# A change to a kernel

A Trainium2 kernel in raw Bass. Each change is traced through the code before it is run; then its result is given, and at the end why.

## The inputs

From the reference program:

~~~python
D_MODEL = 2048
BATCH = 1
SEQ = 256
DEPTH = 2
D_MIX = D_MODEL
RET_HEADS = 4
RET_DIM = D_MIX // 4
RET_HEAD_DIM = RET_DIM // RET_HEADS
RET_CHUNK = 128
ROPE_BASE = 10000.0
HG_HEADS = 4
HG_DIM = D_MIX // 4
HG_HEAD_DIM = HG_DIM // HG_HEADS
HG_CHUNK = 64
M_DIM = D_MIX - RET_DIM - HG_DIM
M_HEAD_DIM = 64
M_HEADS = M_DIM // M_HEAD_DIM
M_GROUPS = 2
M_STATE = 128
M_CONV = 4
M_CHUNK = 128
M_CONV_DIM = M_DIM + 2 * M_GROUPS * M_STATE
D_FF = 4 * D_MODEL
DEEPNORM_ALPHA = (2 * DEPTH) ** 0.25
DEEPNORM_BETA = (8 * DEPTH) ** -0.25
LN_EPS = 1e-5
RMS_EPS = 1e-6
N_ADA = 6
IN_SPLITS = (RET_DIM, RET_DIM, RET_DIM, RET_DIM,
             HG_DIM, HG_DIM, HG_DIM, HG_DIM,
             M_DIM, M_CONV_DIM, M_HEADS)
IN_COLS = 4 * RET_DIM + 4 * HG_DIM + M_DIM + M_CONV_DIM + M_HEADS
kernel_name = "hymba_style_ret_hgrn2_ssd_deepnorm_adaln"
_drawn_inputs = setup_inputs
def setup_inputs(seed: int = 0) -> dict:
    key = jax.random.key(seed)
    ks = jax.random.split(key, 20)
    f32 = jnp.float32
    nrm = lambda k, shp, s: jax.random.normal(k, shp, f32) * s
    dt0 = jnp.exp(jax.random.uniform(ks[12], (DEPTH, M_HEADS), f32, math.log(1e-3), math.log(1e-1)))
    return {
        "x": nrm(ks[0], (BATCH, SEQ, D_MODEL), 1.0),
        "c": nrm(ks[1], (BATCH, D_MODEL), 1.0),
        "positions": jnp.tile(jnp.arange(SEQ, dtype=jnp.int32)[None], (BATCH, 1)),
        "lb_logits": nrm(ks[2], (DEPTH, HG_DIM), 0.1),
        "w_in": nrm(ks[3], (DEPTH, D_MODEL, IN_COLS), D_MODEL ** -0.5),
        "w_out": nrm(ks[4], (DEPTH, D_MIX, D_MODEL), D_MIX ** -0.5 * DEEPNORM_BETA),
        "w_ada": nrm(ks[5], (DEPTH, D_MODEL, N_ADA * D_MODEL), 0.3 * D_MODEL ** -0.5),
        "b_ada": nrm(ks[6], (DEPTH, N_ADA * D_MODEL), 0.02),
        "ln_g": 1.0 + nrm(ks[7], (DEPTH, 2, D_MODEL), 0.02),
        "ln_b": nrm(ks[8], (DEPTH, 2, D_MODEL), 0.02),
        "hg_norm_w": 1.0 + nrm(ks[9], (DEPTH, HG_DIM), 0.02),
        "m_conv_w": nrm(ks[10], (DEPTH, M_CONV, M_CONV_DIM), M_CONV ** -0.5),
        "m_conv_b": nrm(ks[11], (DEPTH, M_CONV_DIM), 0.02),
        "m_dt_bias": dt0 + jnp.log(-jnp.expm1(-dt0)),
        "m_a_log": jnp.log(jax.random.uniform(ks[13], (DEPTH, M_HEADS), f32, 1.0, 16.0)),
        "m_d": 1.0 + nrm(ks[14], (DEPTH, M_HEADS), 0.02),
        "m_norm_w": 1.0 + nrm(ks[15], (DEPTH, M_DIM), 0.02),
        "w1": nrm(ks[16], (DEPTH, D_MODEL, D_FF), D_MODEL ** -0.5),
        "w2": nrm(ks[17], (DEPTH, D_FF, D_MODEL), D_FF ** -0.5 * DEEPNORM_BETA),
    }
def setup_inputs(seed=0):
    import zlib
    import numpy as np
    out = dict(_drawn_inputs(seed))
    spreads = {}
    factors = {'lb_logits': 5.962, 'hg_norm_w': 8.0, 'm_conv_b': 5.687, 'm_d': 8.0, 'm_norm_w': 7.327}
    for name, (base, spread) in spreads.items():
        noise = np.random.default_rng([zlib.crc32(name.encode()), seed]).standard_normal(out[name].shape)
        drawn = base * np.exp(spread * noise) if base else spread * noise
        out[name] = __import__('jax').numpy.asarray(drawn.astype(out[name].dtype))
    for name, factor in factors.items():
        out[name] = (out[name] * factor).astype(out[name].dtype)
    return out
~~~

## The kernel

This version passes the check below. Parts that the changes do not touch are left out, as marked.

~~~python
import math
from contextlib import ExitStack
import numpy as np
import concourse.bass as bass
from concourse import mybir
ALU = mybir.AluOpType
ACT = mybir.ActivationFunctionType
AX = mybir.AxisListType
F32 = mybir.dt.float32
F32R = mybir.dt.float32r
BF16 = mybir.dt.bfloat16
I32 = mybir.dt.int32
ds = bass.ds
P = 128
D = 2048
SEQ = 256
DEPTH = 2
KT = D // P
DFF = 4 * D
# ... lines 20 to 26 stand in the diff
NUNIT = NPASS * KT
FF0 = 9
TAIL, LAST_TAIL = 4, 6
H_AT = {0: 0, 1: 1, 2: 2, 4: 3, 6: 4, 8: 5, 10: 6, 12: 7}
# ... lines 31 to 33 left out
ALPHA = (2 * DEPTH) ** 0.25
# ... lines 35 to 50 stand in the diff
C1 = 6.28125
# ... lines 52 to 54 left out
K_ID, K_TRI, K_DG = 0, 128, 128 + 384
K_KEEP = K_DG + 1024
K_ML = K_KEEP
K_LM, K_FREQ = K_ML + 9 * 128, K_ML + 9 * 128 + 1024
K_ALL = K_FREQ + 64
T_C, T_HGW, T_CB, T_MNW, T_CW, T_LB, T_LNG, T_LNB = 192, 208, 216, 240, 256, 352, 360, 408
def constants():
# ... lines 62 to 78 left out
    for h in range(4):
        lg = float(np.float32(math.log(1.0 - 2.0 ** (-5 - h))))
        k[:, K_DG + h * SEQ:K_DG + (h + 1) * SEQ] = np.where(i >= t, np.exp(lg * np.maximum(i - t, 0)), 0.0) * P ** -0.5
    expo = np.linspace(0.0, 1.0, 64, dtype=np.float32)
# ... lines 83 to 89 stand in the diff
            size = int(np.prod(shape[1:])) * (2 if dt == BF16 else 4)
            if at is None:
                at = place["at"]
                place["at"] += (size + 31) // 32 * 32
            t = nc.alloc_sbuf_tensor_at(name, shape, dt, offset=at)
            return t
# ... lines 96 to 101 stand in the diff
        T2h = sb("T2h", [P, KT, SEQ], F32R)
# ... lines 103 to 105 left out
        RAW = sb("RAW", [P, RAW_SLOTS, UW])
# ... lines 107 to 109 left out
        ACC = sb("ACC", [P, UW])
        K = sb("K", [P, K_KEEP])
        MLR = sb("MLR", [P, 9 * P], F32R)
        LM = sb("LM", [P, 8 * P], BF16)
        COS = sb("COS", [P, 2, 64])
        SIN = sb("SIN", [P, 2, 64])
        PT = sb("PT", [P, 456])
        ADA = sb("ADA", [P, DEPTH * 96])
        CT = sb("CT", [P, KT])
# ... lines 119 to 123 left out
        SC = sb("SC", [P, 2, KT])
        SH = sb("SH", [P, 2, KT])
# ... lines 126 to 142 left out
        SSQ = sb("SSQ", [P, 8])
        DTC = sb("DTC", [P, 2, 2, 16])
# ... lines 145 to 152 left out
        def W(name, kb, shape, dt=F32):
            return sb(name, shape, dt, at=w_at + kb * KB)
# ... lines 155 to 193 left out
        TX = W("TX", 0, [P, 4, SEQ])
# ... lines 195 to 198 left out
        GB = W("GB", 16, [P, D])
# ... lines 200 to 207 stand in the diff
        FREQ = W("FREQ", 12, [P, 64])
        POSI = sb("POSI", [P, 2], I32, at=w_at + 13 * KB)
        POSF = W("POSF", 14, [P, 2])
        ANG = W("ANG", 16, [P, 2, 64])
        RND = W("RND", 17, [P, 2, 64])
        S2 = W("S2", 18, [P, 2, 64])
        E16 = W("E16", 19, [P, KT])
        LX = W("LX", 20, [P, 8])
        LMX = W("LMX", 21, [P, 4])
        AL = W("AL", 22, [16, DEPTH])
        PS = ctx.enter_context(nc.psum_tensor("PS", [P, 8, 512], F32))
        PB = [PS[:, i, :] for i in range(8)]
        class Signal:
            def __init__(self, name, per=0, first=0):
                self.sem = ctx.enter_context(nc.semaphore(name))
# ... lines 223 to 250 stand in the diff
        rs_in = Signal("rs_in", 5)
# ... lines 252 to 259 left out
        hg_logT = Signal("hg_logT", 1)
        hg_log = Signal("hg_log", 1)
        hg_lo = Signal("hg_lo", 1)
# ... lines 263 to 321 left out
        pro_in = Signal("pro_in")
        pro_x = Signal("pro_x")
        pro_T = Signal("pro_T")
        pro_pt = Signal("pro_pt")
        pro_act = Signal("pro_act")
        pro_c = Signal("pro_c")
        pro_cT = Signal("pro_cT")
        pro_k = Signal("pro_k")
        pro_lm = Signal("pro_lm")
        pro_dve = Signal("pro_dve")
# ... lines 332 to 340 left out
        w_in_r = w_in.rearrange("l k n -> (l k) n")
        w_out_r = w_out.rearrange("l k n -> (l k) n")
        w_ada_r = w_ada.rearrange("l k n -> (l k) n")
# ... lines 344 to 350 left out
        ones = K[:, K_TRI + P:K_TRI + P + 1]
# ... lines 352 to 366 left out
        def work(p, b):
            return PB[4 * (1 - p % 2) + b]
        def split_unit(g, m):
            return m < 2 * KT and (g > 0 or m >= KT)
        def ff_pass(g, m):
            if split_unit(g, m):
                return 10 + m // 8
# ... lines 374 to 383 stand in the diff
            return (a - 64) % ADR_SLOTS
# ... lines 385 to 395 stand in the diff
            before = sum(u <= n for u in BY_POOL[layer])
            if by_pool(layer, n):
                return lo_pool.sem, lo_pool.at(layer, before)
            return lo_done.sem, lo_done.at(layer, n + 1 - before)
# ... lines 400 to 406 stand in the diff
            return width(n // KT) if n < FF0 * KT else UW
# ... lines 408 to 411 left out
        def _(sp):
            def ada_load(a):
                q, k = divmod(a, 16)
                if a >= 64 + ADR_SLOTS:
                    sp.wait_ge(ada_mac.sem, ada_added(a - ADR_SLOTS))
                row, col = ADA_SEQ[q] // 12 * D + k * P, ADA_SEQ[q] % 12 * UW
                sp.dma_start(ADR[:, adr_slot(a), :], w_ada_r[row:row + P, col:col + UW]
# ... lines 419 to 443 stand in the diff
                            src = w_out_r[ds(layer * D + OUT_ORDER[kt] * P, P), (p - 7) * UW:(p - 6) * UW]
# ... lines 445 to 461 left out
            for i in range(8):
                r, ch = divmod(i, 4)
                sp.wait_ge(x_out.sem, i + 1)
                cols = slice(ch * 512, (ch + 1) * 512)
                sp.dma_start(out_r[:, r, cols], X[:, r, cols]).then_inc(out_done.sem, 16)
            sp.wait_ge(out_done.sem, 16 * 8)
        @block.gpsimd
        def _(pool):
            link = Order(pool, order["pool"])
            pool.memset(EPS[:, :], LN_EPS)
# ... lines 472 to 485 stand in the diff
                    pool.wait_ge(gated.sem, gated.at(layer, k + b + 1))
                    xc = X[:, r, col:col + 512]
                    pool.tensor_tensor(xc, xc, Y4[:, b, :], ALU.add).then_inc(x_add.sem, 1)
# ... lines 489 to 546 left out
        def _(act):
# ... lines 548 to 565 left out
            for dst, src in ((CS[:, :], c.rearrange("b (t p) -> (b t) p", p=P)), (K[:, 0:P], consts[:, 0:P])):
# ... lines 567 to 572 stand in the diff
                act.dma_start(dst, src, allow_slow_non_contiguous=True).then_inc(pro_in.sem, 16)
            act.wait_ge(pro_T.sem, 1)
# ... lines 575 to 585 stand in the diff
                act.wait_ge(unit_done.sem, unit_done.at(layer, n + 1) - W_SLOTS)
                act.activation(WH[:, wh_slot(layer, n), 0:w], RAW[:, k, 0:w], ACT.Copy).then_inc(hi_done.sem, 1)
            def t_out(tt_, src, k, dst, hi_sig, scale, bias):
                for j in range(2):
# ... lines 590 to 593 left out
                    act.activation(dst[:, j, :], cols, ACT.Identity, bias=b, scale=s).then_inc(hi_sig.sem, 1)
            def h_tiles(layer, s, b):
                if b == 0:
                    act.wait_ge(cols_set.sem, cols_set.at(layer, s + 1))
                if b == 0:
                    act.wait_ge(xT_first.sem, xT_first.at(layer, s + 1))
                for j in range(2):
                    if b or j:
                        act.wait_ge(xT.sem, xT.at(layer, 8 * s + b + 1))
                    kt = 2 * b + j
                    cols = x_bank(layer, s, kt)[:, j * SEQ:(j + 1) * SEQ]
                    bias, scale = SH[:, s, kt:kt + 1], SC[:, s, kt:kt + 1]
# ... lines 606 to 611 stand in the diff
                act.wait_ge(t2_T.sem, t2_T.at(layer, which))
# ... lines 613 to 633 left out
            def layer_norm(layer, s, n):
# ... lines 635 to 641 left out
                if 2 * layer + s + 1 < 2 * DEPTH:
# ... lines 643 to 649 stand in the diff
# ... lines 650 to 673 left out
            def conv_tap3(layer, p, src, dst, first, count):
                act.wait_ge(set_free.sem, set_free.at(layer, p + 1))
                for j in range(count):
                    t = first + j
                    act.activation(dst[:, j, :], src[:, j, :], ACT.Identity, bias=cCB[:, t:t + 1],
                                   scale=cCW[:, 3, t:t + 1]).then_inc(cv_in.sem, 1)
            def hg_out(layer, i, p):
# ... lines 681 to 683 left out
# ... lines 684 to 717 stand in the diff
# ... lines 718 to 842 left out
        def _(dve):
            link = Order(dve, order["dve"])
            tt, ts, stt = dve.tensor_tensor, dve.tensor_scalar, dve.scalar_tensor_tensor
            def ada_mul(a):
                q, k = divmod(a, 16)
# ... lines 848 to 854 stand in the diff
                    ins = stt(ACC[:, :], w, CT[:, k:k + 1], ACC[:, :], ALU.mult, ALU.add)
                ins.then_inc(ada_mac.sem, 1)
            def ada_out(sum_count, col, bank_ap):
                dve.wait_ge(ada_sum.sem, sum_count)
# ... lines 859 to 865 stand in the diff
                    ins = stt(gb, work(p, 2 + h)[:, :], 1.0, gb, ALU.add, ALU.add)
                ins.then_inc(ada_cols.sem, 1)
            def conditioning_out(q, p, b):
# ... lines 869 to 882 stand in the diff
                dve.tensor_copy(cMNW[:, :], PT[:, ds(layer * 8 + T_MNW, 8)])
                dve.tensor_copy(cCW[:, :, :], PT[:, ds(layer * 48 + T_CW, 48)])
                dve.tensor_copy(cLB[:, :], LBT[:, ds(layer * 4, 4)])
                dve.tensor_copy(cOML[:, :], OML[:, ds(layer * 4, 4)])
                dve.tensor_copy(cMD[:, :], MD[:, ds(layer * 16, 16)])
                dve.tensor_copy(cDTB[:, :], DTB[:, ds(layer, 1)])
                dve.tensor_copy(cNA[:, :], NA[:, ds(layer, 1)])
            def tables():
# ... lines 891 to 904 left out
                ts(ANG[:, :, :], ANG[:, :, :], 3.1415925, -3.1415925, ALU.min, ALU.max).then_inc(pro_dve.sem, 1)
            def tables_end():
                dve.wait_ge(pro_act.sem, 5)
                ts(NA[:, :], AL[:, :], -1.0, None, ALU.mult)
                link(tt(LMX[:, :], LX[:, 0:4], LX[:, 4:8], ALU.add))
                link(dve.reciprocal(LMX[:, :], LMX[:, :]))
                dve.memset(LBT[:, 0:4], 0.0)
                link(tt(LBT[:, 4:8], LX[:, 4:8], LMX[:, :], ALU.mult))
# ... lines 913 to 944 stand in the diff
                tt(WL[:, k, 0:w], RAW[:, k, 0:w], WH[:, wh_slot(layer, n), 0:w].bitcast(F32),
                   ALU.subtract).then_inc(lo_done.sem, 1)
# ... lines 947 to 949 left out
            def h_lo(layer, s, b):
                for kt in (2 * b, 2 * b + 1):
                    t_lo(TX, hT_tx, hT_tx.at(layer, 16 * s + kt + 1), kt, HTh[:, kt, :], HTl[:, kt, :], hT_ready)
# ... lines 953 to 1094 left out
            def sub_layer_cols(layer, s):
                a0, li = layer * 96 + 48 * s, 2 * layer + s - 1
                dve.wait_ge(ada_cols.sem, cols_at(layer, 3 + 6 * s))
                sc, sh, shift = SC[:, s, :], SH[:, s, :], ADA[:, ds(a0, 16)]
                if li < 0:
                    ts(sc, ADA[:, ds(a0 + 16, 16)], 1.0, None, ALU.add)
                    dve.tensor_copy(sh, shift).then_inc(cols_set.sem, 1)
                else:
                    link(ts(sc, ADA[:, ds(a0 + 16, 16)], 1.0, None, ALU.add))
                    link(tt(sh, sc, PT[:, T_LNB + 16 * li:T_LNB + 16 * li + 16], ALU.mult))
                    tt(sh, sh, shift, ALU.add)
                    tt(sc, sc, PT[:, T_LNG + 16 * li:T_LNG + 16 * li + 16], ALU.mult).then_inc(cols_set.sem, 1)
# ... lines 1107 to 1116 left out
            def hg_mask(layer, i, p):
# ... lines 1118 to 1124 left out
                    dve.wait_ge(hg_o.sem, hg_o.at(layer, i))
# ... lines 1126 to 1144 stand in the diff
                            lo_split(layer, n + AHEAD)
# ... lines 1146 to 1149 left out
                        if at == (8, 11):
                            sub_layer_cols(layer, 1)
# ... lines 1152 to 1161 stand in the diff
                                ts(fh, fh, cOML[:, h:h + 1], cLB[:, h:h + 1], ALU.mult, ALU.add
# ... lines 1163 to 1169 stand in the diff
                            ins.then_inc(hg_lo.sem, 1)
# ... lines 1171 to 1348 left out
        def _(pe):
            mm, tr = pe.matmul, pe.transpose
            def ada_sums(mac_count, bank_ap):
                pe.wait_ge(ada_mac.sem, mac_count)
                for i in range(8):
                    ins = mm(bank_ap[:, i:i + 1], ACC[:, i * P:(i + 1) * P], ones, start=True, stop=True)
                ins.then_inc(ada_sum.sem, 1)
            def gate_sums(mac_count, p):
                pe.wait_ge(ada_mac.sem, mac_count)
                for h in range(2):
                    ins = mm(work(p, 2 + h)[:, :], ones_all, ACC[:, h * 512:(h + 1) * 512], start=True, stop=True)
# ... lines 1360 to 1373 stand in the diff
            for j, rows in enumerate((P, P, 104, 96)):
# ... lines 1375 to 1377 left out
            def x_transpose(layer, s, b):
                if b >= 4:
                    pe.wait_ge(hT_tx.sem, hT_tx.at(layer, 16 * s + 2 * (b - 4) + 2))
                if b == 3 and (layer or s):
                    pe.wait_ge(hT_tx.sem, hT_tx.at(layer, 16 * s + 2))
                pe.wait_ge(x_ready.sem, x_ready.at(layer, 6 * s + (2 if b == 0 else 4 if b < 4 else 6)) - 6)
                for j in range(2):
                    for r in range(2):
                        kt = 2 * b + j
                        ins = tr(x_bank(layer, s, kt)[:, j * SEQ + r * P:j * SEQ + (r + 1) * P],
                                 X[:, r, kt * P:(kt + 1) * P], ident)
# ... lines 1389 to 1411 stand in the diff
                for i, (a, w) in enumerate(((HTh, WH), (HTh, WL), (HTl, WH))):
                    if i == 0:
                        pe.wait_ge(hT_hi.sem, hT_hi.at(layer, 16 * s + kt + 1))
                    if i == 2:
                        pe.wait_ge(hT_ready.sem, hT_ready.at(layer, 16 * s + kt + 1))
                    for j in range(8):
                        dst = bank(p, j // 2)[:, (j % 2) * SEQ:(j % 2 + 1) * SEQ]
                        ins = mm(dst, w[:, slot[w is WL], j * P:(j + 1) * P], a[:, kt, :],
                                 start=first and i == 0 and j % 2 == 0, stop=last and i == 2, skip_group_check=True)
                ins.then_inc(unit_done.sem, 1)
# ... lines 1422 to 1513 left out
            def rows_to_t2(src, bank_of, n):
                for j in range(n):
                    for r in range(2):
# ... lines 1517 to 1529 stand in the diff
                    if p == 4:
# ... lines 1531 to 1540 left out
                        pe.wait_ge(t2_hi.sem, t2_hi.at(layer, 16))
# ... lines 1542 to 1552 stand in the diff
                                    ins = tr(work(1, t)[:, h * P:(h + 1) * P], E[:, 2 * h + t, :], ident)
                            ins.then_inc(hg_logT.sem, 1)
                        if p in (2, 3) and kt in HG_X:
                            i = (p - 2) * 4 + HG_X.index(kt)
                            if i == 0:
                                pe.wait_ge(hg_lo.sem, hg_lo.at(layer, 1))
# ... lines 1559 to 1686 left out
                for g in range(GROUPS):
                    for m in range(4 * KT):
# ... lines 1689 to 1720 left out
                        if n in ADA_DUE[layer]:
# ... lines 1722 to 1727 left out
                            else:
# ... lines 1729 to 1735 stand in the diff
                mm(work(15, ch)[:, :], ident, LNB[:, ch * 512:(ch + 1) * 512], start=True, stop=False)
# ... lines 1737 to 1742 left out
def kernel(**inputs):
# ... lines 1744 to 1747 left out
    arrays, args = {}, []
    for name in _INS + ["consts"]:
# ... lines 1750 to 1755 stand in the diff
    return r.results[0]["out_0"]
~~~

## The check

Each version is built for the chip and then run in the instruction-level simulator with its race detector on. The run must end, and the outputs must be finite and agree with the reference within bounds. A version can fail by a data race, a semaphore race, a deadlock, NaN or inf, wrong values, a read of memory that it has not written, or a refusal by the build. The simulator fills memory that was never written with NaN and refuses most reads of bytes that still belong to an earlier tile.

## Change 1, to the kernel above

~~~diff
--- before.py
+++ after.py
@@ -20,7 +20,16 @@
 IN_COLS = 6672
 UW = 1024
 RAW_SLOTS, W_SLOTS, ADR_SLOTS = 9, 6, 3
-PRO_SLOTS = 16
+PRO_SLOTS = 4
+FIRST = [[(1, 1), (0, 0), (0, 1), (1, 0)] if 1 <= b <= 4 else [(0, 0), (0, 1), (1, 0), (1, 1)] for b in range(8)]
+FIRST_TILES = [(b, 2 * b + j, which) for b in range(8) for j, which in FIRST[b]]
+BY_TENSOR = [4 * b for b in range(1, 5)]
+BY_VECTOR = [i for i in range(32) if i not in BY_TENSOR]
+FIRST_UNITS = [[(0, 2 * b), (0, 2 * b + 1)] + ([(1, 2 * b - 8), (1, 2 * b - 7)] if b >= 4 else []) for b in range(8)]
+FIRST_ORDER = [u for units in FIRST_UNITS for u in units]
+EARLY = len(FIRST_ORDER)
+PASS0_END = FIRST_ORDER.index((0, 15)) + 1
+PRE = {1: 8, 3: 9, 4: 10, 8: 12, 9: 13, 11: 14, 15: 15}
 AHEAD = 4
 ADA_LAG = 5
 NPASS = 25
@@ -35,16 +44,17 @@
 LN_EPS, RMS_EPS = 1e-5, 1e-6
 ADA_SEQ = [0, 1, 2, 3, 6, 7, 8, 9, 4, 5, 10, 11, 12, 13, 14, 15, 18, 19, 20, 21, 16, 17, 22, 23]
 ADA_POS = {q: s for s, q in enumerate(ADA_SEQ)}
-ADA_PLAN = [[(6, 0, 18), (7, 19, 34), (8, 35, 50), (9, 75, 92), (4, 93, 106), (5, 107, 134),
+ADA_PLAN = [[(6, 24, 35), (7, 36, 50), (8, 51, 92), (9, 93, 106), (4, 107, 125), (5, 126, 140),
              (10, 144, 172), (11, 173, 195), (12, 196, 220), (13, 221, 248), (14, 249, 266),
              (15, 267, 292), (18, 293, 315), (19, 316, 340), (20, 341, 364), (21, 365, 392)],
             [(16, 80, 106), (17, 107, 134), (22, 144, 172), (23, 173, 195)]]
+SPARSE = [51, 54, 57, 60, 63, 67, 71, 75, 78, 80, 82, 84, 85, 87, 89, 91]
 ADA_AT = [{}, {}]
 ADA_DUE = [{due: q for q, _, due in plan} for plan in ADA_PLAN]
 for plan, at_ in zip(ADA_PLAN, ADA_AT):
     for q_, n0, due in plan:
         for k_ in range(16):
-            at_.setdefault(n0 + k_ * (due - n0) // 16, []).append(16 * ADA_POS[q_] + k_)
+            at_.setdefault(SPARSE[k_] if q_ == 8 else n0 + k_ * (due - n0) // 16, []).append(16 * ADA_POS[q_] + k_)
 COL0 = [2048, 3072, 5120, 6144, 0, 1024, 4096]
 OUT_ORDER = [4, 5, 6, 7, 0, 1, 2, 3] + list(range(8, 16))
 TWO_PI = 2 * math.pi
@@ -83,7 +93,7 @@
     k[:, K_FREQ:K_FREQ + 64] = np.float32(1.0) / (np.float32(10000.0) ** expo)
     return k
 def hybrid_trunk(nc, x, c, positions, lb_logits, w_in, w_out, w_ada, b_ada, ln_g, ln_b, hg_norm_w,
-                 m_conv_w, m_conv_b, m_dt_bias, m_a_log, m_d, m_norm_w, w1, w2, consts, out):
+                 m_conv_w, m_conv_b, m_dt_bias, m_a_log, m_d, m_norm_w, w1, w2, consts, ada_first, x_turned, out):
     with ExitStack() as ctx:
         place = {"at": (nc.sbuf_base + 63) // 64 * 64}
         def sb(name, shape, dt=F32, at=None):
@@ -96,6 +106,7 @@
         base = place["at"]
         X = sb("X", [P, 2, D])
         DIAG = sb("DIAG", [P, P], at=place["at"])
+        XT = sb("XT", [P, KT, 2, SEQ], at=place["at"])
         HT = sb("HT", [P, KT, 2, SEQ], F32R)
         HTh, HTl = HT[:, :, 0, :], HT[:, :, 1, :]
         t2h_at = place["at"]
@@ -200,8 +211,8 @@
         LNB = W("LNB", 24, [P, D])
         Y4 = W("Y4", 0, [P, 4, 512])
         FS, SQ = Y4[:, 0:2, :], Y4[:, 2:4, :]
-        PACC = [[ACC, W("ACC2", 24, [P, UW])], [W("ACC3", 28, [P, UW]), W("ACC4", 4, [P, UW])]]
-        RAW2 = sb("RAW2", [P, PRO_SLOTS - RAW_SLOTS, UW], at=t2h_at)
+        FT = sb("FT", [P, PRO_SLOTS, D], at=t2h_at)
+        CROW = W("CROW", 24, [P, D])
         ST = W("ST", 0, [P, 4, P])
         CS = W("CS", 3, [KT, P])
         LMs = W("LMs", 8, [P, 1024])
@@ -223,28 +234,35 @@
                 self.per, self.first = per, first
             def at(self, layer, count):
                 return self.first + layer * self.per + count
-        raw_in = [Signal(f"raw_in{i}", 0, 16 * 64 // PRO_SLOTS) for i in range(RAW_SLOTS)]
-        raw2_in = [Signal(f"raw2_in{i}") for i in range(PRO_SLOTS - RAW_SLOTS)]
+        raw_in = [Signal(f"raw_in{i}") for i in range(RAW_SLOTS)]
+        pro_tile = [Signal(f"pro_tile{i}") for i in range(PRO_SLOTS)]
+        pro_crow = Signal("pro_crow")
+        pro_silu = Signal("pro_silu")
+        pro_xt = Signal("pro_xt")
+        pro_ct = Signal("pro_ct")
+        pro_dot = Signal("pro_dot")
+        pro_pe = Signal("pro_pe")
+        pro_cols = Signal("pro_cols")
         hi_done = Signal("hi_done", NUNIT)
         lo_done = Signal("lo_done", NUNIT - len(BY_POOL[0]))
         lo_pool = Signal("lo_pool", len(BY_POOL[0]))
         unit_done = Signal("unit_done", NUNIT, W_SLOTS)
         set_free = Signal("set_free", 7)
         ada_in = [Signal(f"ada_in{i}") for i in range(ADR_SLOTS)]
-        ada_mac = Signal("ada_mac", 192, 64 + 2)
-        ada_sum = Signal("ada_sum", 12, 4)
-        ada_cols = Signal("ada_cols", 12, 4)
+        ada_mac = Signal("ada_mac")
+        ada_sum = Signal("ada_sum")
+        ada_cols = Signal("ada_cols")
         ada_total = Signal("ada_total")
         tail = Signal("tail", 6)
         x_ready = Signal("x_ready", 12, 6)
         x_res = Signal("x_res", 2)
         x_out = Signal("x_out")
-        xT = Signal("xT", 16)
-        xT_first = Signal("xT_first", 2)
+        xT = Signal("xT", 16, -8)
+        xT_first = Signal("xT_first", 2, -1)
         hT_hi = Signal("hT_hi", 32)
         hT_tx = Signal("hT_tx", 32)
         hT_ready = Signal("hT_ready", 32)
-        cols_set = Signal("cols_set", 2)
+        cols_set = Signal("cols_set", 2, -1)
         t2_T = Signal("t2_T", 3)
         t2_hi = Signal("t2_hi", 16)
         t2_ready = Signal("t2_ready", 16)
@@ -374,10 +392,16 @@
             return FF0 if m < KT else 12 + m // KT
         def ff_sums(layer, g, a):
             return ff_sum.at(layer, 8 * g - 4 + 2 * (a + 1))
+        def pre(layer, kt):
+            return (1, kt if layer else PRE[kt])
         def is_gate(q):
             return q % 12 // 2 in (2, 5)
+        def summed(q):
+            return ADA_POS[q] + 1 - 4
+        def blocks_of(q):
+            return 16 * summed(q)
         def cols_at(layer, q):
-            return ADA_POS[12 * layer + q] + 1
+            return summed(12 * layer + q)
         def x_bank(layer, s, kt):
             return work(s * FF0, 3 if kt == 1 and (layer or s) else kt // 2 % 4)
         def adr_slot(a):
@@ -385,11 +409,11 @@
         def ada_arrived(a):
             return ada_in[adr_slot(a)].sem, 16 * ((a - 64) // ADR_SLOTS + 1)
         def ada_added(a):
-            return a + 1 + 2
-        def pro_slot(a):
-            i = a % PRO_SLOTS
-            return (RAW[:, i, :], raw_in[i].sem) if i < RAW_SLOTS else (RAW2[:, i - RAW_SLOTS, :],
-                                                                        raw2_in[i - RAW_SLOTS].sem)
+            return a + 1 - 64
+        def tile_used(i):
+            if i in BY_TENSOR:
+                return pro_pe.sem, BY_TENSOR.index(i) + 1
+            return pro_dot.sem, BY_VECTOR.index(i) + 1
         def by_pool(layer, n):
             return n in BY_POOL[layer]
         def lo_ready(layer, n):
@@ -400,7 +424,7 @@
         def raw_slot(layer, n):
             return (layer * NUNIT + n) % RAW_SLOTS
         def raw_landed(layer, n):
-            return raw_in[0].first + 16 * ((layer * NUNIT + n) // RAW_SLOTS + 1)
+            return 16 * ((layer * NUNIT + n) // RAW_SLOTS + 1)
         def wh_slot(layer, n):
             return (layer * NUNIT + n) % W_SLOTS
         def unit_width(n):
@@ -419,25 +443,33 @@
                              ).then_inc(ada_in[adr_slot(a)].sem, 16)
             def raw_load(layer, n, src):
                 slot = raw_slot(layer, n)
-                if layer == 0 and n < RAW_SLOTS:
-                    sp.wait_ge(ada_mac.sem, 2 + 64 - PRO_SLOTS + n + 1)
-                else:
+                if layer or n >= RAW_SLOTS:
                     sp.wait_ge(unit_done.sem, unit_done.at(layer, n + 1) - RAW_SLOTS)
                 if len(src.shape) == 3:
                     dst = RAW[:, slot, :].rearrange("p (t n) -> p t n", t=2)
                 else:
                     dst = RAW[:, slot, 0:src.shape[1]]
                 sp.dma_start(dst, src).then_inc(raw_in[slot].sem, 16)
-            for a in range(64):
-                if a >= PRO_SLOTS:
-                    sp.wait_ge(ada_mac.sem, a - PRO_SLOTS + 3)
-                dst, arrived = pro_slot(a)
-                sp.dma_start(dst, w_ada_r[(a % 16) * P:(a % 16 + 1) * P, (a // 16) * UW:(a // 16 + 1) * UW]
-                             ).then_inc(arrived, 16)
+            sp.dma_start(CROW[:, :], c.squeeze(0).partition_broadcast(P)).then_inc(pro_crow.sem, 16)
+            n = 0
+            for b in range(8):
+                for i in range(4 * b, 4 * b + 4):
+                    if i >= PRO_SLOTS:
+                        sp.wait_ge(*tile_used(i - PRO_SLOTS))
+                    sp.dma_start(FT[:, i % PRO_SLOTS, :], ada_first[i]).then_inc(pro_tile[i % PRO_SLOTS].sem, 16)
+                    if i % 8 == 0:
+                        t0 = i // 2
+                        sp.dma_start(XT[:, t0:t0 + 4, 1, :], x_turned[t0 * P:(t0 + 4) * P, :].rearrange(
+                            "(t p) n -> p t n", p=P)).then_inc(pro_xt.sem, 16)
+                for p, kt in FIRST_UNITS[b]:
+                    raw_load(0, n, w_in_r[kt * P:(kt + 1) * P, COL0[p]:COL0[p] + UW])
+                    n += 1
             for layer in range(DEPTH):
                 for p in range(FF0):
                     for kt in range(KT):
                         n = p * KT + kt
+                        if layer == 0 and n < EARLY:
+                            continue
                         if p < 7:
                             src = w_in_r[ds(layer * D + kt * P, P), COL0[p]:COL0[p] + width(p)]
                         else:
@@ -472,14 +504,15 @@
             pool.memset(RV[:, :], 1.0)
             pool.memset(RR[:, :], 1.0).then_inc(unit_done.sem, W_SLOTS)
             pool.memset(IDLE[:, :], 0.0)
-            pool.memset(SSQ[:, :], 1.0).then_inc(ada_mac.sem, 2)
+            pool.memset(SSQ[:, :], 1.0)
+            pool.wait_ge(pro_dot.sem, 14)
+            for dst, src in ((LMs[:, :], consts[:, K_LM:K_LM + 1024]), (MLR[:, :], consts[:, K_ML:K_LM]),
+                             (K[:, K_DG:], consts[:, K_DG:K_KEEP])):
+                pool.dma_start(dst, src).then_inc(pro_k.sem, 16)
+            pool.wait_ge(pro_dot.sem, len(BY_VECTOR))
             pool.dma_start(X[:, :, :], x_r).then_inc(pro_x.sem, 16)
             pool.wait_ge(pro_x.sem, 16)
             pool.memset(NMR[:, :], 0.0).then_inc(x_ready.sem, 6)
-            pool.wait_ge(ada_mac.sem, 64 + 2)
-            for dst, src in ((LMs[:, :], consts[:, K_LM:K_LM + 1024]), (MLR[:, :], consts[:, K_ML:K_LM]),
-                             (K[:, K_DG:], consts[:, K_DG:K_KEEP])):
-                pool.dma_start(dst, src).then_inc(pro_k.sem, 16)
             def add_y(layer, k, half):
                 for b in range(4):
                     r, col = b // 2, half * UW + (b % 2) * 512
@@ -567,6 +600,8 @@
                 act.dma_start(dst, src).then_inc(pro_c.sem, 16)
             for dst, src in first:
                 act.dma_start(dst, src).then_inc(pro_st.sem, 16)
+            act.wait_ge(pro_crow.sem, 16)
+            act.activation(CROW[:, :], CROW[:, :], ACT.Silu).then_inc(pro_silu.sem, 1)
             act.wait_ge(pro_cT.sem, 1)
             act.activation(E16[:, :], PB[0][:, 0:KT], ACT.Exp, scale=-1.0).then_inc(pro_act.sem, 1)
             for dst, src in loads:
@@ -575,11 +610,6 @@
             act.activation(PT[:, :], PB[1][:, 0:456], ACT.Copy).then_inc(pro_pt.sem, 1)
             act.wait_ge(pro_in.sem, 16 * 6)
             act.activation(AL[:, :], AL[:, :], ACT.Exp).then_inc(pro_act.sem, 1)
-            act.wait_ge(pro_dve.sem, 1)
-            act.activation(LX[:, :], LX[:, :], ACT.Exp).then_inc(pro_act.sem, 1)
-            act.wait_ge(pro_dve.sem, 2)
-            act.activation(SIN[:, :, :], ANG[:, :, :], ACT.Sin).then_inc(pro_act.sem, 1)
-            act.activation(S2[:, :, :], ANG[:, :, :], ACT.Sin, scale=0.5).then_inc(pro_act.sem, 1)
             def hi_split(layer, n):
                 w, k = unit_width(n), raw_slot(layer, n)
                 act.wait_ge(raw_in[k].sem, raw_landed(layer, n))
@@ -606,6 +636,16 @@
                     act.activation(HTh[:, kt, :], cols, ACT.Identity, bias=bias, scale=scale).then_inc(hT_hi.sem, 1)
                     if kt >= 4:
                         act.wait_ge(hT_ready.sem, hT_ready.at(layer, 16 * s + kt - 3))
+                    act.activation(TX[:, kt % 4, :], cols, ACT.Identity, bias=bias, scale=scale
+                                   ).then_inc(hT_tx.sem, 1)
+            def first_tiles(b):
+                act.wait_ge(pro_cols.sem, b + 1)
+                act.wait_ge(pro_xt.sem, 16 * (b // 2 + 1))
+                for kt in (2 * b, 2 * b + 1):
+                    cols, bias, scale = XT[:, kt, 1, :], SH[:, 0, kt:kt + 1], SC[:, 0, kt:kt + 1]
+                    act.activation(HTh[:, kt, :], cols, ACT.Identity, bias=bias, scale=scale).then_inc(hT_hi.sem, 1)
+                    if kt >= 4:
+                        act.wait_ge(hT_ready.sem, hT_ready.at(0, kt - 3))
                     act.activation(TX[:, kt % 4, :], cols, ACT.Identity, bias=bias, scale=scale
                                    ).then_inc(hT_tx.sem, 1)
             def t2_chunk(layer, which, p, banks, kt0, count0, weights=None):
@@ -643,7 +683,7 @@
                     h_tiles(layer + s, 1 - s, 0)
                 next_split(layer, n + 1)
             def evacuate(layer, p):
-                act.wait_ge(unit_done.sem, unit_done.at(layer, KT * (p + 1)))
+                act.wait_ge(unit_done.sem, unit_done.at(layer, KT * (p + 1) if layer or p else PASS0_END))
                 halves = [(r, h) for r in range(2) for h in range(2)]
                 if p == 0:
                     act.activation(QT[:, 0:2, :], bank(0, 0)[:, :], ACT.Copy)
@@ -684,34 +724,47 @@
                 act.activation(LF[:, t, h * P:(h + 1) * P], o, ACT.Copy)
                 act.activation(HJ[:, :], o, ACT.Square, accum_out=SSQ[:, t * 4 + h:t * 4 + h + 1]
                                ).then_inc(hg_oe.sem, 1)
+            act.wait_ge(pro_pt.sem, 1)
             act.activation(ACT_IDLE[:, :], PT[:, 0:1], ACT.Identity)
-            for n in range(2):
-                hi_split(0, n)
-            h_tiles(0, 0, 0)
-            for n in range(2, W_SLOTS):
+            n = 0
+            for b in range(8):
+                first_tiles(b)
+                for _ in FIRST_UNITS[b]:
+                    hi_split(0, n)
+                    n += 1
+                if b == 1:
+                    act.wait_ge(pro_dve.sem, 1)
+                    act.activation(LX[:, :], LX[:, :], ACT.Exp).then_inc(pro_act.sem, 1)
+                    act.wait_ge(pro_dve.sem, 2)
+                    act.activation(SIN[:, :, :], ANG[:, :, :], ACT.Sin).then_inc(pro_act.sem, 1)
+                    act.activation(S2[:, :, :], ANG[:, :, :], ACT.Sin, scale=0.5).then_inc(pro_act.sem, 1)
+            for n in range(EARLY, EARLY + AHEAD):
                 hi_split(0, n)
             for layer in range(DEPTH):
                 for p in range(FF0):
                     for kt in range(KT):
                         n = p * KT + kt
+                        if layer == 0 and n < EARLY:
+                            continue
                         if W_SLOTS <= n + AHEAD < FF0 * KT + 2:
                             hi_split(layer, n + AHEAD)
                         at = (p, kt)
                         if p == 0 and kt % 2 == 0 and kt < 14:
                             h_tiles(layer, 0, kt // 2 + 1)
-                        if at == (1, 3) and layer == 0:
+                        if at == (1, 15) and layer == 0:
+                            act.wait_ge(pro_x.sem, 16)
                             for r in range(2):
                                 act.activation(X[:, r, :], X[:, r, :], ACT.Copy, scale=ALPHA)
                         if at == (8, 6):
                             scale_ln(layer, 0)
-                        if at == (1, 1) and layer == 0:
+                        if at == pre(layer, 1) and layer == 0:
                             act.wait_ge(pro_lm.sem, 1)
-                        if kt == 1 and 1 <= p <= 7:
+                        if at == pre(layer, 1) or kt == 1 and 2 <= p <= 7:
                             evacuate(layer, p - 1)
-                        if at == (1, 4):
+                        if at == pre(layer, 4):
                             act.wait_ge(hg_f.sem, hg_f.at(layer, 4))
                             act.activation(E[:, :, :], EQ[:, :, :], ACT.Ln).then_inc(hg_lnf.sem, 1)
-                        if at == (1, 9):
+                        if at == pre(layer, 9):
                             act.wait_ge(hg_logT.sem, hg_logT.at(layer, 1))
                             act.activation(LFh[:, 0, :], work(1, 0)[:, :], ACT.Copy)
                             act.activation(LFh[:, 1, :], work(1, 1)[:, :], ACT.Copy).then_inc(hg_log.sem, 1)
@@ -848,7 +901,8 @@
                 w = ADR[:, adr_slot(a), :]
                 dve.wait_ge(*ada_arrived(a))
                 if k == 0:
-                    dve.wait_ge(ada_sum.sem, q)
+                    if q > 4:
+                        dve.wait_ge(ada_sum.sem, q - 4)
                     ins = ts(ACC[:, :], w, CT[:, 0:1], None, ALU.mult)
                 else:
                     dve.wait_ge(ada_mac.sem, ada_added(a - 1))
@@ -859,7 +913,7 @@
                 tt(ADA[:, ds(col, 8)], bank_ap[:, 0:8], PT[:, ds(col, 8)], ALU.add).then_inc(ada_cols.sem, 1)
             def gate_out(q, p):
                 layer, s, half = q // 12, q % 12 // 6, q % 2
-                dve.wait_ge(ada_sum.sem, ADA_POS[q] + 1)
+                dve.wait_ge(ada_sum.sem, summed(q))
                 dve.wait_ge(gb_in[half].sem, gb_in[half].at(layer, 16 * (s + 1)))
                 for h in range(2):
                     gb = GB[:, half * UW + h * 512:half * UW + (h + 1) * 512]
@@ -869,14 +923,14 @@
                 if is_gate(q):
                     gate_out(q, p)
                 elif q in turned:
-                    dve.wait_ge(ada_sum.sem, ADA_POS[q] + 1)
+                    dve.wait_ge(ada_sum.sem, summed(q))
                     at = 4 * (1 - p % 2) + 2
                     dve.tensor_reduce(TOTAL[:, :], PS[:, at:at + 2, :].rearrange("p b (i k) -> p (b i) k", k=P), AX.X,
                                       ALU.add).then_inc(ada_total.sem, 1)
                     dve.wait_ge(ada_total.sem, turned.index(q) + 1)
                     tt(ADA[:, ds(q * 8, 8)], TOTAL[:, :], PT[:, ds(q * 8, 8)], ALU.add).then_inc(ada_cols.sem, 1)
                 else:
-                    ada_out(ADA_POS[q] + 1, q * 8, work(p, b))
+                    ada_out(summed(q), q * 8, work(p, b))
             def layer_cols(layer):
                 dve.tensor_copy(cHGW[:, :], PT[:, ds(layer * 4 + T_HGW, 4)])
                 dve.tensor_copy(cCB[:, :], PT[:, ds(layer * 12 + T_CB, 12)])
@@ -913,32 +967,6 @@
                 ts(OML[:, :], LBT[:, :], -1.0, 1.0, ALU.mult, ALU.add)
                 link(tt(S2[:, :, :], S2[:, :, :], S2[:, :, :], ALU.mult))
                 link(ts(COS[:, :, :], S2[:, :, :], -2.0, 1.0, ALU.mult, ALU.add))
-            dve.wait_ge(pro_act.sem, 1)
-            link(ts(E16[:, :], E16[:, :], 1.0, None, ALU.add))
-            link(dve.reciprocal(E16[:, :], E16[:, :]))
-            link(tt(CT[:, :], E16[:, :], PB[0][:, 0:KT], ALU.mult))
-            for a in range(64):
-                if a == 32:
-                    tables()
-                if a == 16:
-                    dve.wait_ge(pro_pt.sem, 1)
-                if a == 40:
-                    tables_end()
-                    layer_cols(0)
-                block_, arrived = pro_slot(a)
-                chains = 2 if a < 48 else 1
-                acc, k = PACC[a // 16 % 2][a % chains], a % 16
-                dve.wait_ge(arrived, 16 * (a // PRO_SLOTS + 1))
-                if k < chains:
-                    if a >= 32:
-                        dve.wait_ge(ada_sum.sem, a // 16 - 1)
-                    ins = ts(acc[:, :], block_, CT[:, k:k + 1], None, ALU.mult)
-                else:
-                    dve.wait_ge(ada_mac.sem, a + 3 - chains)
-                    ins = stt(acc[:, :], block_, CT[:, k:k + 1], acc[:, :], ALU.mult, ALU.add)
-                ins.then_inc(ada_mac.sem, 1)
-                if a >= 16 and a % 16 == 8:
-                    ada_out(a // 16, (a // 16 - 1) * 8, PB[3])
             def lo_split(layer, n):
                 w, k = unit_width(n), raw_slot(layer, n)
                 dve.wait_ge(hi_done.sem, hi_done.at(layer, n + 1))
@@ -1126,19 +1154,58 @@
                 link(tt(MS[:, 0:4, :], MS[:, 0:4, :], MS[:, 4:8, :], ALU.add))
                 link(tt(MS[:, 0:2, :], MS[:, 0:2, :], MS[:, 2:4, :], ALU.add))
                 tt(SM[:, :], MS[:, 0, :], MS[:, 1, :], ALU.add).then_inc(hg_sm.sem, 1)
-            lo_split(0, 0)
-            ada_out(4, 24, PB[3])
-            sub_layer_cols(0, 0)
-            for n in range(1, 4):
-                lo_split(0, n)
-            h_lo(0, 0, 0)
-            for n in range(4, W_SLOTS):
+            def dot(i):
+                _, kt, which = FIRST_TILES[i]
+                w = FT[:, i % PRO_SLOTS, :]
+                dve.wait_ge(pro_tile[i % PRO_SLOTS].sem, 16 * (i // PRO_SLOTS + 1))
+                stt(w, w, 1.0, CROW[:, :], ALU.mult, ALU.mult, accum_out=ADA[:, ds(16 * which + kt, 1)]
+                    ).then_inc(pro_dot.sem, 1)
+            def first_cols(b):
+                dve.wait_ge(pro_dot.sem, sum(i < 4 * b + 4 for i in BY_VECTOR))
+                k = 2 * b
+                tt(SH[:, 0, k:k + 2], ADA[:, ds(k, 2)], PT[:, ds(k, 2)], ALU.add)
+                if 4 * b in BY_TENSOR:
+                    stt(SC[:, 0, k:k + 1], ADA[:, ds(16 + k, 1)], 1.0, PT[:, ds(16 + k, 1)], ALU.add, ALU.add)
+                    dve.wait_ge(pro_pe.sem, BY_TENSOR.index(4 * b) + 1)
+                    ins = stt(SC[:, 0, k + 1:k + 2], PB[3 + b][:, 0:1], 1.0, PT[:, ds(17 + k, 1)], ALU.add, ALU.add)
+                else:
+                    ins = stt(SC[:, 0, k:k + 2], ADA[:, ds(16 + k, 2)], 1.0, PT[:, ds(16 + k, 2)], ALU.add, ALU.add)
+                ins.then_inc(pro_cols.sem, 1)
+            dve.wait_ge(pro_silu.sem, 1)
+            n = 0
+            for b in range(8):
+                for i in range(4 * b, 4 * b + 4):
+                    if i in BY_VECTOR:
+                        dot(i)
+                    if i == 0:
+                        dve.wait_ge(pro_act.sem, 1)
+                        link(ts(E16[:, :], E16[:, :], 1.0, None, ALU.add))
+                        link(dve.reciprocal(E16[:, :], E16[:, :]))
+                        tt(CT[:, :], E16[:, :], PB[0][:, 0:KT], ALU.mult).then_inc(pro_ct.sem, 1)
+                if b == 0:
+                    dve.wait_ge(pro_pt.sem, 1)
+                first_cols(b)
+                for _ in FIRST_UNITS[b]:
+                    lo_split(0, n)
+                    n += 1
+                h_lo(0, 0, b)
+                if b == 1:
+                    tables()
+                if b == 2:
+                    tables_end()
+                    layer_cols(0)
+                if b == 7:
+                    dve.wait_ge(pro_k.sem, 16 * 3)
+                    dve.tensor_copy(LM[:, :], LMs[:, :]).then_inc(pro_lm.sem, 1)
+            for n in range(EARLY, EARLY + AHEAD):
                 lo_split(0, n)
             for layer in range(DEPTH):
                 for p in range(FF0):
                     for kt in range(KT):
                         n = p * KT + kt
                         at = (p, kt)
+                        if layer == 0 and n < EARLY:
+                            continue
                         if p in (2, 3) and kt in HG_M:
                             hg_mask(layer, (p - 2) * 4 + HG_M.index(kt), p)
                         if (layer or n + AHEAD >= W_SLOTS) and n + AHEAD < FF0 * KT + 2:
@@ -1152,10 +1219,7 @@
                         if n - 2 in ADA_DUE[layer]:
                             q = ADA_DUE[layer][n - 2]
                             conditioning_out(q, p, ada_bank(n - 2))
-                        if at == (0, 12) and layer == 0:
-                            dve.wait_ge(pro_k.sem, 16 * 3)
-                            dve.tensor_copy(LM[:, :], LMs[:, :]).then_inc(pro_lm.sem, 1)
-                        if at == (1, 3):
+                        if at == pre(layer, 3):
                             dve.wait_ge(set_free.sem, set_free.at(layer, 1))
                             for h in range(4):
                                 fh = EQ[:, 2 * h:2 * h + 2, :]
@@ -1163,7 +1227,7 @@
                                    ).then_inc(hg_f.sem, 1)
                             dve.wait_ge(hg_f.sem, hg_f.at(layer, 4))
                             ts(KTt[:, :, :], EQ[:, :, :], -1.0, 1.0, ALU.mult, ALU.add).then_inc(hg_k.sem, 1)
-                        if at == (1, 11):
+                        if at == pre(layer, 11):
                             dve.wait_ge(hg_log.sem, hg_log.at(layer, 1))
                             for t in range(2):
                                 ins = tt(LFl[:, t, :], work(1, t)[:, :], LFh[:, t, :].bitcast(F32), ALU.subtract)
@@ -1360,14 +1424,14 @@
                 ins.then_inc(ada_sum.sem, 1)
             def conditioning_sums(q, p, b):
                 if is_gate(q):
-                    gate_sums(16 * (ADA_POS[q] + 1) + 2, p)
+                    gate_sums(blocks_of(q), p)
                 elif q in turned:
-                    pe.wait_ge(ada_mac.sem, 16 * (ADA_POS[q] + 1) + 2)
+                    pe.wait_ge(ada_mac.sem, blocks_of(q))
                     for i in range(8):
                         ins = tr(work(p, 2 + i // 4)[:, i % 4 * P:(i % 4 + 1) * P], ACC[:, i * P:(i + 1) * P], ident)
                     ins.then_inc(ada_sum.sem, 1)
                 else:
-                    ada_sums(16 * (ADA_POS[q] + 1) + 2, work(p, b))
+                    ada_sums(blocks_of(q), work(p, b))
             pe.wait_ge(pro_c.sem, 16 * 2)
             tr(PB[0][:, 0:KT], CS[:, :], ident[0:KT, 0:KT]).then_inc(pro_cT.sem, 1)
             pe.wait_ge(pro_st.sem, 16 * 10)
@@ -1389,23 +1453,13 @@
                     if b == 0 and j == 0:
                         ins.then_inc(xT_first.sem, 1)
                 ins.then_inc(xT.sem, 1)
-            for q in range(4):
-                if q:
-                    pe.wait_ge(ada_cols.sem, q)
-                else:
-                    pe.wait_ge(pro_in.sem, 16 * 6)
-                if q == 3:
-                    pe.wait_ge(ada_mac.sem, 60 + 2)
-                    for b in range(4):
-                        x_transpose(0, 0, b)
-                pe.wait_ge(ada_mac.sem, 16 * (q + 1) + 2)
-                for i in range(8):
-                    cols = slice(i * P, (i + 1) * P)
-                    even, odd = PACC[q % 2]
-                    ins = mm(PB[3][:, i:i + 1], even[:, cols], ones, start=True, stop=q == 3)
-                    if q < 3:
-                        ins = mm(PB[3][:, i:i + 1], odd[:, cols], ones, start=False, stop=True)
-                ins.then_inc(ada_sum.sem, 1)
+            def first_dot(b):
+                i = 4 * b
+                pe.wait_ge(pro_tile[i % PRO_SLOTS].sem, 16 * (i // PRO_SLOTS + 1))
+                for k in range(KT):
+                    ins = mm(PB[3 + b][:, 0:1], FT[:, i % PRO_SLOTS, k * P:(k + 1) * P], CT[:, k:k + 1], start=k == 0,
+                             stop=k == KT - 1)
+                ins.then_inc(pro_pe.sem, 1)
             def first_unit(layer, s, n, p, kt, first, last):
                 pe.wait_ge(*lo_ready(layer, n))
                 slot = (wh_slot(layer, n), raw_slot(layer, n))
@@ -1517,13 +1571,26 @@
                         ins = tr(bank_of(j // 2)[:, (j % 2) * SEQ + r * P:(j % 2) * SEQ + (r + 1) * P],
                                  src[:, r, j * P:(j + 1) * P], ident)
                 ins.then_inc(t2_T.sem, 1)
+            pe.wait_ge(pro_ct.sem, 1)
+            n = 0
+            for b in range(8):
+                if 4 * (b + 1) in BY_TENSOR:
+                    first_dot(b + 1)
+                for p, kt in FIRST_UNITS[b]:
+                    if p == 0:
+                        first_unit(0, 0, n, 0, kt, kt == 0, kt == KT - 1)
+                    else:
+                        unit(0, n, n, 1, kt, (HTh, HTl), "rows", kt == 0, False)
+                    n += 1
             for layer in range(DEPTH):
                 for p in range(FF0):
                     kind = "bc" if p == 3 else "cols" if p in (0, 2) else "rows"
-                    if p == 1:
+                    if p == 1 and layer:
                         pe.wait_ge(hT_tx.sem, hT_tx.at(layer, 16))
                     if p >= 2:
                         pe.wait_ge(set_free.sem, set_free.at(layer, p - 1))
+                    if p == 2 and layer == 0:
+                        pe.wait_ge(hg_lo.sem, hg_lo.at(layer, 1))
                     if p == 3:
                         pe.wait_ge(hg_ms.sem, hg_ms.at(layer, 4))
                         pe.wait_ge(hg_sx.sem, hg_sx.at(layer, 2))
@@ -1542,11 +1609,13 @@
                     for kt in range(KT):
                         n = p * KT + kt
                         at = (p, kt)
+                        if layer == 0 and n < EARLY:
+                            continue
                         if n - 3 in ADA_DUE[layer]:
-                            pe.wait_ge(ada_cols.sem, ADA_POS[ADA_DUE[layer][n - 3]] + 1)
-                        if p == 0 and kt in H_AT and (layer or H_AT[kt] >= 4):
+                            pe.wait_ge(ada_cols.sem, summed(ADA_DUE[layer][n - 3]))
+                        if p == 0 and kt in H_AT:
                             x_transpose(layer, 0, H_AT[kt])
-                        if at == (1, 8):
+                        if at == pre(layer, 8):
                             pe.wait_ge(hg_lnf.sem, hg_lnf.at(layer, 1))
                             for h in range(4):
                                 for t in range(2):
@@ -1729,7 +1798,7 @@
                                 pe.wait_ge(gated.sem, gated.at(layer, g * 8 + 12))
                             conditioning_sums(ADA_DUE[layer][n], p, 3)
                         if n - 3 in ADA_DUE[layer]:
-                            pe.wait_ge(ada_cols.sem, ADA_POS[ADA_DUE[layer][n - 3]] + 1)
+                            pe.wait_ge(ada_cols.sem, summed(ADA_DUE[layer][n - 3]))
             pe.wait_ge(ln_gb_in.sem, ln_gb_in.at(DEPTH - 1, 64))
             pe.wait_ge(gated.sem, gated.at(DEPTH - 1, 36))
             for ch in range(4):
@@ -1750,6 +1819,15 @@
         a = constants() if name == "consts" else np.ascontiguousarray(inputs[name])
         arrays[f"in_{name}"] = a
         args.append(nc.dram_tensor(f"in_{name}", a.shape, mybir.dt.from_np(a.dtype), kind="ExternalInput").ap())
+    rows = np.ascontiguousarray(inputs["w_ada"][0, :, 0:2 * D])
+    tiles = []
+    for _, kt, which in FIRST_TILES:
+        w = rows[:, which * D + kt * P:which * D + (kt + 1) * P]
+        tiles.append(w.reshape(KT, P, P).transpose(1, 0, 2).reshape(P, D) if len(tiles) in BY_TENSOR else w.T)
+    laid = {"ada_first": np.ascontiguousarray(np.stack(tiles)), "x_turned": np.ascontiguousarray(inputs["x"][0].T)}
+    for name, a in laid.items():
+        arrays[f"in_{name}"] = a
+        args.append(nc.dram_tensor(f"in_{name}", a.shape, mybir.dt.from_np(a.dtype), kind="ExternalInput").ap())
     args.append(nc.dram_tensor("out_0", (1, SEQ, D), F32, kind="ExternalOutput").ap())
     hybrid_trunk(nc, *args)
     r = _run(nc, [arrays], core_ids=[0])
~~~

### Trace

1. Hunks in order.
- Constants: PRO_SLOTS 16→4, new early-unit tables.
- ADA_PLAN starts at unit 24, and SPARSE is added.
- Two new DRAM inputs, `ada_first` and `x_turned`.
- XT is laid over HT, FT over `t2h_at`, and CROW at W 24. RAW2 and PACC go.
- Signals: new pro_*; changed offsets on raw_in, ada_*, xT, xT_first and cols_set.
- Helpers: `pre`, `summed`, `blocks_of`, `tile_used`.
- SP: a new prologue loading CROW, tiles, XT and raw units.
- Pool: SSQ loses its increment, the constants now load ahead of X, and X loads later.
- ACT: Silu on CROW, `first_tiles`, a moved table block, moved pass-1 events.
- DVE: `dot`, `first_cols`, the early loop, a moved LM copy.
- PE: `first_dot` into PB[4..7], the early unit order, no layer-0 s=0 x_transpose.
- Host: builds the two arrays.

2. Early order. FIRST_UNITS gives b=0..3 two units each (n=0..7) and b=4..7 four each (n=8..23). The set is pass 0, all 16 kt, plus pass 1, kt 0..7, so EARLY=24 and it covers p*KT+kt < 24 exactly. (0,15) stands at index 21, so PASS0_END=22. `evacuate(0,0)` runs at (1,8), n=24, and waits for 22 units. The counts agree.

3. Tile slots. FIRST_TILES has 32 entries; BY_TENSOR=[4,8,12,16], all slot 0.
- Tile 4 waits `pro_dot`≥1, tile 8 waits `pro_pe`≥1, and tile 20 waits `pro_pe`≥4.
- Tile 5 waits dot 1 (`pro_dot`≥2); tile 9 waits dot 5, BY_VECTOR index 4, value 5.
- The readers wait on `pro_tile[i % 4]` for 16*(i//4+1); tile 31 waits slot 3 for 128.
Each slot has its own semaphore, and a reload follows the reader, so these waits are unambiguous.

4. Do the first_dot banks collide? `first_dot(1..4)` writes PB[4]..PB[7], column 0. DVE `first_cols(b)` reads PB[3+b] after `pro_pe`. Pass 1 begins at n=10 (b=4), after unit (0,8), whose HT tiles wait for `pro_cols`≥5, incremented by the instruction that reads PB[7]. PB[0] is free because PE waits `pro_ct`. PB[1] is free because the `lo_split(0,0)` behind unit 0 comes after DVE's `pro_pt` wait. No conflict appears.

5. Numbers. The host transposes vector tiles, so each partition is an output column and the row is the contraction; `stt(... CROW ..., accum_out=ADA[...])` is the dot product. Tensor tiles are [p, k*128+m], used as stationary against CT[:,k:k+1], giving a column in PB. FIRST[b] for b=1..4 begins with (1,1), i.e. scale of kt 2b+1, which is what `SC[:, 0, k+1:k+2]` takes. `first_cols(b)` waits for all vector dots of the group. Values agree.

6. XT over HT. `XT[:, kt, 1, :]` are the bytes of HTl[kt]. ACT reads them for HTh and then TX, and increments hT_tx; `h_lo` hands `hT_tx.at(0, kt+1)` to `t_lo` before HTl is written. A later XT DMA covers other kt. The bytes are safe, provided the first reader really sees its DMA complete.

7. That completion rests on `act.wait_ge(pro_xt.sem, 16 * (b // 2 + 1))`. Four DMAs (i=0, 8, 16, 24) all increment the one `pro_xt` by 16. Can the second be in flight while the wait for 16 is pending?
- XT DMA 0 issues after tile 0. SP then does tiles 1..3 and raw units 0, 1, which have no wait.
- Tile 4 waits dot 0; tiles 5..7 wait dots 1..3. These need tiles 0..3, CROW and Silu, none of them XT.
- Raw units 2, 3 have no wait, since n<9.
- Tile 8 waits `pro_pe`≥1, from `first_dot(1)`. On PE that stands before `first_unit` for b=0 and needs only `pro_ct` and tile 4. CT comes from DVE right after dot 0 and from `pro_act`≥1.
- Right after tile 8, XT DMA 1 issues.
Nothing in this chain waits for `pro_xt` or for HTh.

8. Does the queue close it? Both go out on SP. The Trainium skill's DMA page states that completion is not FIFO per issuing engine, and that two DMAs in flight sharing a semaphore let the later one's engine increments fill the earlier one's count. If nothing else orders them, `pro_xt`≥16 can be met by a mixture of DMA 0 and DMA 1.

9. The middle trip repeats it. For the wait of 32 (b=2), DMA 2 issues after tile 16, behind `pro_pe`≥3. `first_dot(3)` precedes the units of b=2, the first consumers of DMA 1. Tiles 13..15 wait dots 9..11, which DVE runs before `h_lo(0,0,2)`. Again nothing in this chain waits for `pro_xt`≥32. The wait of 64 at b=6 takes the total and is sound. Elsewhere (`raw_in`, `ada_in`, `pro_tile`) each slot has its own signal; `pro_k`, `pro_in` and `pro_c` are waited at their totals.

10. Deadlock? Raw n=9..11 need units 0..2; n=23 needs unit 14. ACT hi_split(0,27) needs unit 21. `first_tiles` for kt≥4 waits hT_ready from group b-2. ACT at b=1 waits pro_dve 1 and 2, which DVE gives in `tables()` after `h_lo(0,0,1)`. By then ACT has finished both hi_splits of b=1. It runs through.

11. W region. TX (0–4 KiB) overlaps ST and CS, whose PE reads end before ACT passes pro_T and pro_cT. CROW takes 24–32 KiB; LNB comes later, with its load in left-out lines. FT takes 32 KiB from t2h_at; T2h holds 16 KiB of it and what follows is left out.

12. SSQ memset lost its increment. Later Pool instructions carry increments (`x_ready`); the Pool queue is FIFO, and the same partitions belong to the same core. ACT's first SSQ write comes after LM, hence after Pool issued the pro_k DMAs. This is a weaker order than before, possibly harmless.

13. Left-out lines: BY_POOL contents and the ada_load/ada_mul loops. Whether an early unit is given to Pool, or an ada load keyed below n=24 is skipped, cannot be settled here.

14. Weighing. Arithmetic, slots and banks hold in the printed lines. The riskiest element is `pro_xt`: partial waits on a semaphore fed by several DMAs that may overlap. If the order is missing, it is met at the first tiles on every run, although in time the data would probably arrive. The forecast is a semaphore race; a pass remains possible if the detector orders DMAs of one queue.

Verdict before the run: it fails with a semaphore race (chance of passing: 34 in 100).

### Result

The version passed the check. It also gave the right result on a Trainium2 chip.

## Why change 1 passed

A near version failed with a data race:

~~~text
PsumBankConflict: PSUM bank conflict (core 0): PE WRITE(PS) and the earlier Activation READ(PS) both use PSUM bank 0, partitions 0-31, and nothing orders them: the earlier instruction is Activation instruction #98 and engine PE is only synchronized with Activation instructions through #96.
Prior Instruction I-2902 : ACT Activation wait:S[hg_logT]>=1 out=[dt.float32r@LFh_104_set:[[1024, 128], [1, 512]]] in=[dt.float32@PS_set:[[4096, 128], [1, 512]], 0, 1, 0] func=ActivationFunctionType.Copy 
[cut]
~~~

From that version to this one:

~~~diff
--- before.py
+++ after.py
@@ -1590,4 +1590,6 @@
                     if p >= 2:
                         pe.wait_ge(set_free.sem, set_free.at(layer, p - 1))
+                    if p == 2 and layer == 0:
+                        pe.wait_ge(hg_lo.sem, hg_lo.at(layer, 1))
                     if p == 3:
                         pe.wait_ge(hg_ms.sem, hg_ms.at(layer, 4))
~~~

The delicate place is bank 0 at the start of pass 2. `work(1, 0)` is `PB[0]`. Change 1 moves the layer-0 pass-1 steps through `PRE`: the `hg_logT` transposes from kt 8 to 12, ACT's copy of `work(1, 0)` from 9 to 13, DVE's read of `work(1, t)` from 11 to 14. `bank` itself is not printed; the message shows a PE write to bank 0 that nothing orders after the `hg_logT` copy into `LFh`, which reads that bank.

In the earlier kernel the copy (n=25) stood before `hi_split` of unit 32, made at n=28 under `AHEAD = 4`, and the DVE read (n=27) before `lo_split` of unit 32. Unit 32's operand wait therefore covered the copy, and also the DVE read if `BY_POOL`, which is not printed, leaves that unit's split to DVE. Now the copy comes at n=29, after that split. `set_free.at(layer, 1)` marks the pass-0 evacuation, at n=24, and cannot cover it.

`pe.wait_ge(hg_lo.sem, hg_lo.at(layer, 1))` at `p == 2 and layer == 0` restores the order: `hg_lo` follows DVE's reads, which wait for `hg_log`, which follows ACT's copies. Without it, PE was synchronized only through Activation #96, while the reader is #98. The rule that two engines may not share a bank and quadrant is in the message and in the Trainium skill's PSUM page.

The trace in hindsight. Step 4 closed "No conflict appears" after checking only the prologue's banks. Step 1 named "moved pass-1 events", yet no step followed them into pass 2, where the added `hg_lo` wait stands. Comparing `PRE`'s 13 and 14 with `AHEAD = 4` would have shown that the old implicit order was gone and what replaced it.

Steps 7 to 9 show only that no wait on `pro_xt` itself makes one of its DMAs complete before the next issues, for the waits of 16 and 32. The forecast assumed that the checker reports this. It did not, likely because the tiles issued behind each `pro_xt` DMA on the same queue are waited for by their dots, and SP waits for those dots before it issues the next. The passing version still has these partial waits. The Trainium skill's DMA page says two in-flight DMAs sharing a semaphore can satisfy such a wait early. Here the tiles waited for between one `pro_xt` DMA and the next likely keep two from being in flight together.

To carry over. When a change delays a PSUM read relative to a split-ahead pipeline, check whether the next writer of that bank was ordered only by the operand wait, and find the explicit wait that replaces it.
